# Decode attention of the latent layer: earlier softmax maximum for the last sequence, placed in another PSUM tile

A Trainium2 kernel in raw Bass, reviewed for correctness before it was run.

## The reference

~~~python
import jax, jax.numpy as jnp
from jax import lax
import numpy as np
D_MODEL = 1024
BATCH = 1
SEQ = 512
DEPTH = 2
DEC_BATCH = 8
DEC_SEQ = 1
PAST_LEN = 4096
PAGE_SIZE = 128
N_AB = (DEPTH + 1) // 2
N_C = DEPTH // 2
EPS = 1e-6
D_A = D_MODEL // 2
CONV_W = 31
H_B = 4
D_BV = D_MODEL // 2
D_BK = D_BV // 2
DK_B = D_BK // H_B
DV_B = D_BV // H_B
GATE_RANK = 16
GATE_TAU = 16.0
GLA_CHUNK = 64
D_IN_AB = 2 * D_A + 2 * D_BK + 2 * D_BV + GATE_RANK
H_C = 16
D_NOPE = 64
D_ROPE = 32
D_V = 64
R_Q = 384
R_KV = 256
D_IN_C = R_Q + R_KV + D_ROPE
ROPE_BASE = 10000.0
MLA_SCALE = (D_NOPE + D_ROPE) ** -0.5
Q_BLOCK = 128
H_P = 8
N_KEYS = 128
N_EXPERTS = N_KEYS * N_KEYS
D_KEY = 256
D_HALF = D_KEY // 2
TOPK = 16
PEER_BLOCK = 128
kernel_name = 'hybrid_conv_gla_mla_peer_step'
def rms_norm(x, g):
    xf = x.astype(jnp.float32)
    y = xf * lax.rsqrt(jnp.mean(xf * xf, axis=-1, keepdims=True) + EPS)
    return (y * g.astype(jnp.float32)).astype(x.dtype)
def layer_norm(x, g, b):
    xf = x.astype(jnp.float32)
    mu = jnp.mean(xf, axis=-1, keepdims=True)
    xc = xf - mu
    y = xc * lax.rsqrt(jnp.mean(xc * xc, axis=-1, keepdims=True) + EPS)
    return (y * g.astype(jnp.float32) + b.astype(jnp.float32)).astype(x.dtype)
def rope(x, pos):
    half = D_ROPE // 2
    inv = jnp.power(ROPE_BASE, -jnp.arange(half, dtype=jnp.float32) / half)
    ang = pos.astype(jnp.float32)[:, None] * inv[None, :]
    shape = (ang.shape[0],) + (1,) * (x.ndim - 3) + (half,)
    cos = jnp.cos(ang).reshape(shape)
    sin = jnp.sin(ang).reshape(shape)
    xf = x.astype(jnp.float32)
    x1, x2 = xf[..., :half], xf[..., half:]
    return jnp.concatenate([x1 * cos - x2 * sin, x1 * sin + x2 * cos], axis=-1).astype(x.dtype)
def gla_scan(q, k, v, log_a, s0):
    B, T, H, _ = q.shape
    DV = v.shape[-1]
    c = min(GLA_CHUNK, T)
    nc = -(-T // c)
    pad = nc * c - T
    def chunks(a):
        a = jnp.pad(a.astype(jnp.float32), ((0, 0), (0, pad), (0, 0), (0, 0)))
        return jnp.moveaxis(a.reshape(B, nc, c, H, a.shape[-1]), 1, 0)
    idx = jnp.arange(c)
    causal = (idx[:, None] >= idx[None, :])[None, :, :, None, None]
    def step(s, inp):
        qc, kc, vc, gc = inp
        b = jnp.cumsum(gc, axis=1)
        o_inter = jnp.einsum('bihk,bhkv->bihv', qc * jnp.exp(b), s)
        decay = jnp.exp(jnp.where(causal, b[:, :, None] - b[:, None, :], -jnp.inf))
        attn = jnp.einsum('bihk,bijhk->bhij', qc, decay * kc[:, None])
        o_intra = jnp.einsum('bhij,bjhv->bihv', attn, vc)
        b_end = b[:, -1]
        s_new = jnp.exp(b_end)[..., None] * s + jnp.einsum(
            'bjhk,bjhv->bhkv', kc * jnp.exp(b_end[:, None] - b), vc)
        return s_new, o_inter + o_intra
    s_fin, o = lax.scan(step, s0.astype(jnp.float32),
                        (chunks(q), chunks(k), chunks(v), chunks(log_a)))
    o = jnp.moveaxis(o, 0, 1).reshape(B, nc * c, H, DV)[:, :T]
    return o, s_fin
def even_layer(x, conv_buf, s0, norm_g, w_in, conv_w, conv_b, ln_g, ln_b,
               w_gate, b_gate, head_g, w_out):
    B, T, _ = x.shape
    z = rms_norm(x, norm_g) @ w_in
    offs = [D_A, 2 * D_A, 2 * D_A + D_BK, 2 * D_A + 2 * D_BK,
            2 * D_A + 2 * D_BK + D_BV, 2 * D_A + 2 * D_BK + 2 * D_BV]
    a_val, a_gate, q, k, v, r, g_low = jnp.split(z, offs, axis=-1)
    u = a_val * jax.nn.sigmoid(a_gate)
    ubuf = jnp.concatenate([conv_buf.astype(u.dtype), u], axis=1)
    c = lax.conv_general_dilated(ubuf, conv_w.astype(u.dtype)[:, None, :], (1,), 'VALID',
                                 dimension_numbers=('NWC', 'WIO', 'NWC'),
                                 feature_group_count=D_A) + conv_b
    a_out = jax.nn.silu(layer_norm(c, ln_g, ln_b))
    new_buf = ubuf[:, ubuf.shape[1] - (CONV_W - 1):]
    log_a = jax.nn.log_sigmoid((g_low @ w_gate + b_gate).astype(jnp.float32)) / GATE_TAU
    o, s_new = gla_scan(q.reshape(B, T, H_B, DK_B) * DK_B ** -0.5,
                        k.reshape(B, T, H_B, DK_B),
                        v.reshape(B, T, H_B, DV_B),
                        log_a.reshape(B, T, H_B, DK_B), s0)
    b_out = rms_norm(o, head_g).astype(x.dtype).reshape(B, T, D_BV) * jax.nn.silu(r)
    y = jnp.concatenate([a_out, b_out], axis=-1) @ w_out
    return x + y, new_buf, s_new.astype(x.dtype)
def mla_attend(q_lat, q_pe, ckv, kpe, ckv_past, kpe_past):
    B, T, H, R = q_lat.shape
    qb = min(Q_BLOCK, T)
    nb = -(-T // qb)
    pad = nb * qb - T
    def blocks(a):
        a = jnp.pad(a, ((0, 0), (0, pad)) + ((0, 0),) * (a.ndim - 2))
        return jnp.moveaxis(a.reshape((B, nb, qb) + a.shape[2:]), 1, 0)
    starts = jnp.arange(nb, dtype=jnp.int32) * qb
    kidx = jnp.arange(T, dtype=jnp.int32)
    def block(args):
        ql, qp, start = args
        qidx = start + jnp.arange(qb, dtype=jnp.int32)
        s = (jnp.einsum('bqhr,bkr->bhqk', ql, ckv)
             + jnp.einsum('bqhd,bkd->bhqk', qp, kpe)).astype(jnp.float32) * MLA_SCALE
        s = jnp.where(kidx[None, :] <= qidx[:, None], s, -jnp.inf)
        if ckv_past is None:
            p = jax.nn.softmax(s, axis=-1).astype(ckv.dtype)
            return jnp.einsum('bhqk,bkr->bqhr', p, ckv)
        sp = (jnp.einsum('bqhr,bkr->bhqk', ql, ckv_past)
              + jnp.einsum('bqhd,bkd->bhqk', qp, kpe_past)).astype(jnp.float32) * MLA_SCALE
        p = jax.nn.softmax(jnp.concatenate([sp, s], axis=-1), axis=-1).astype(ckv.dtype)
        n_past = ckv_past.shape[1]
        return (jnp.einsum('bhqk,bkr->bqhr', p[..., :n_past], ckv_past)
                + jnp.einsum('bhqk,bkr->bqhr', p[..., n_past:], ckv))
    o = lax.map(block, (blocks(q_lat), blocks(q_pe), starts))
    return jnp.moveaxis(o, 0, 1).reshape(B, nb * qb, H, R)[:, :T]
def odd_layer(x, pos, ckv_past, kpe_past, norm_g, w_in, q_norm_g, kv_norm_g,
              w_q_b, w_uk, w_uv, w_out):
    B, T, _ = x.shape
    z = rms_norm(x, norm_g) @ w_in
    c_q, c_kv, k_pe = jnp.split(z, [R_Q, R_Q + R_KV], axis=-1)
    q = (rms_norm(c_q, q_norm_g) @ w_q_b).reshape(B, T, H_C, D_NOPE + D_ROPE)
    q_nope = q[..., :D_NOPE]
    q_pe = rope(q[..., D_NOPE:], pos)
    ckv = rms_norm(c_kv, kv_norm_g)
    kpe = rope(k_pe, pos)
    q_lat = jnp.einsum('bthn,rhn->bthr', q_nope, w_uk)
    o_lat = mla_attend(q_lat, q_pe, ckv, kpe, ckv_past, kpe_past)
    o = jnp.einsum('bthr,rhv->bthv', o_lat, w_uv).reshape(B, T, H_C * D_V)
    return x + o @ w_out, ckv, kpe
def peer(h, w_q, sub_keys, u_tab, v_tab):
    lead = h.shape[:-1]
    xf = h.reshape(-1, D_MODEL)
    n = xf.shape[0]
    q = (xf @ w_q).reshape(n, H_P, 2, D_HALF)
    s = jnp.einsum('nhcd,hckd->nhck', q, sub_keys).astype(jnp.float32)
    s_top, i_top = lax.top_k(s, TOPK)
    cand = (s_top[:, :, 0, :, None] + s_top[:, :, 1, None, :]).reshape(n, H_P, TOPK * TOPK)
    c_top, c_idx = lax.top_k(cand, TOPK)
    i1 = jnp.take_along_axis(i_top[:, :, 0], c_idx // TOPK, axis=-1)
    i2 = jnp.take_along_axis(i_top[:, :, 1], c_idx % TOPK, axis=-1)
    ids = i1 * N_KEYS + i2
    gates = jax.nn.softmax(c_top, axis=-1).astype(h.dtype)
    blk = min(PEER_BLOCK, n)
    nb = -(-n // blk)
    pad = nb * blk - n
    def blocks(a):
        a = jnp.pad(a, ((0, pad),) + ((0, 0),) * (a.ndim - 1))
        return a.reshape((nb, blk) + a.shape[1:])
    def block(args):
        xb, ib, gb = args
        act = jax.nn.gelu(jnp.einsum('td,thkd->thk', xb, u_tab[ib]), approximate=False) * gb
        return jnp.einsum('thk,thkd->td', act, v_tab[ib])
    out = lax.map(block, (blocks(xf), blocks(ids), blocks(gates)))
    return out.reshape(nb * blk, D_MODEL)[:n].reshape(lead + (D_MODEL,))
def setup_inputs(seed: int = 0) -> dict:
    key = jax.random.key(seed)
    keys = list(jax.random.split(key, 48))
    def nrm(shape, scale):
        return jax.random.normal(keys.pop(), shape, jnp.float32) * scale
    def gain(shape):
        return 1.0 + nrm(shape, 0.02)
    n_pages = PAST_LEN // PAGE_SIZE
    n_used = DEC_BATCH * n_pages
    n_pool = n_used + max(1, n_used // 4)
    page_table = jax.random.permutation(keys.pop(), n_pool)[:n_used].reshape(
        DEC_BATCH, n_pages).astype(jnp.int32)
    return {
        'x_prompt': nrm((BATCH, SEQ, D_MODEL), 1.0),
        'x_sample': nrm((DEC_BATCH, DEC_SEQ, D_MODEL), 1.0),
        'cache_ckv': nrm((N_C, n_pool, PAGE_SIZE, R_KV), 1.0),
        'cache_kpe': nrm((N_C, n_pool, PAGE_SIZE, D_ROPE), 1.0),
        'state_conv': nrm((N_AB, DEC_BATCH, CONV_W - 1, D_A), 0.5),
        'state_gla': nrm((N_AB, DEC_BATCH, H_B, DK_B, DV_B), 0.5),
        'page_table': page_table,
        'ab_norm': gain((N_AB, D_MODEL)),
        'ab_w_in': nrm((N_AB, D_MODEL, D_IN_AB), D_MODEL ** -0.5),
        'conv_w': nrm((N_AB, CONV_W, D_A), CONV_W ** -0.5),
        'conv_b': nrm((N_AB, D_A), 0.02),
        'conv_ln_g': gain((N_AB, D_A)),
        'conv_ln_b': nrm((N_AB, D_A), 0.02),
        'gla_w_gate': nrm((N_AB, GATE_RANK, D_BK), GATE_RANK ** -0.5),
        'gla_b_gate': nrm((N_AB, D_BK), 0.1),
        'gla_head_g': gain((N_AB, DV_B)),
        'ab_w_out': nrm((N_AB, D_A + D_BV, D_MODEL), (D_A + D_BV) ** -0.5),
        'c_norm': gain((N_C, D_MODEL)),
        'c_w_in': nrm((N_C, D_MODEL, D_IN_C), D_MODEL ** -0.5),
        'c_q_norm': gain((N_C, R_Q)),
        'c_kv_norm': gain((N_C, R_KV)),
        'c_w_q_b': nrm((N_C, R_Q, H_C * (D_NOPE + D_ROPE)), R_Q ** -0.5),
        'c_w_uk': nrm((N_C, R_KV, H_C, D_NOPE), R_KV ** -0.5),
        'c_w_uv': nrm((N_C, R_KV, H_C, D_V), R_KV ** -0.5),
        'c_w_out': nrm((N_C, H_C * D_V, D_MODEL), (H_C * D_V) ** -0.5),
        'ffn_norm': gain((DEPTH, D_MODEL)),
        'peer_w_q': nrm((DEPTH, D_MODEL, H_P * D_KEY), D_MODEL ** -0.5),
        'peer_keys': nrm((DEPTH, H_P, 2, N_KEYS, D_HALF), D_HALF ** -0.5),
        'peer_u': nrm((DEPTH, N_EXPERTS, D_MODEL), D_MODEL ** -0.5),
        'peer_v': nrm((DEPTH, N_EXPERTS, D_MODEL), (H_P * TOPK) ** -0.5),
        'final_norm': gain((D_MODEL,)),
    }
def reference(x_prompt, x_sample, cache_ckv, cache_kpe, state_conv, state_gla, page_table,
              ab_norm, ab_w_in, conv_w, conv_b, conv_ln_g, conv_ln_b, gla_w_gate, gla_b_gate,
              gla_head_g, ab_w_out, c_norm, c_w_in, c_q_norm, c_kv_norm, c_w_q_b, c_w_uk,
              c_w_uv, c_w_out, ffn_norm, peer_w_q, peer_keys, peer_u, peer_v, final_norm):
    xp, xs = x_prompt, x_sample
    bp, tp = xp.shape[0], xp.shape[1]
    bs, ts = xs.shape[0], xs.shape[1]
    pos_p = jnp.arange(tp, dtype=jnp.int32)
    pos_s = PAST_LEN + jnp.arange(ts, dtype=jnp.int32)
    ckv_p, kpe_p, ckv_s, kpe_s = [], [], [], []
    conv_p, conv_s, gla_p, gla_s = [], [], [], []
    for l in range(DEPTH):
        j = l // 2
        if l % 2 == 0:
            prm = (ab_norm[j], ab_w_in[j], conv_w[j], conv_b[j], conv_ln_g[j], conv_ln_b[j],
                   gla_w_gate[j], gla_b_gate[j], gla_head_g[j], ab_w_out[j])
            zero_buf = jnp.zeros((bp, CONV_W - 1, D_A), xp.dtype)
            zero_s = jnp.zeros((bp, H_B, DK_B, DV_B), xp.dtype)
            xp, cb, sb = even_layer(xp, zero_buf, zero_s, *prm)
            conv_p.append(cb)
            gla_p.append(sb)
            xs, cb, sb = even_layer(xs, state_conv[j], state_gla[j], *prm)
            conv_s.append(cb)
            gla_s.append(sb)
        else:
            prm = (c_norm[j], c_w_in[j], c_q_norm[j], c_kv_norm[j], c_w_q_b[j],
                   c_w_uk[j], c_w_uv[j], c_w_out[j])
            xp, ck, kp = odd_layer(xp, pos_p, None, None, *prm)
            ckv_p.append(ck)
            kpe_p.append(kp)
            ckv_past = cache_ckv[j][page_table].reshape(bs, -1, R_KV)
            kpe_past = cache_kpe[j][page_table].reshape(bs, -1, D_ROPE)
            xs, ck, kp = odd_layer(xs, pos_s, ckv_past, kpe_past, *prm)
            ckv_s.append(ck)
            kpe_s.append(kp)
        xp = xp + peer(rms_norm(xp, ffn_norm[l]), peer_w_q[l], peer_keys[l], peer_u[l], peer_v[l])
        xs = xs + peer(rms_norm(xs, ffn_norm[l]), peer_w_q[l], peer_keys[l], peer_u[l], peer_v[l])
    y_prompt = rms_norm(xp, final_norm)
    y_sample = rms_norm(xs, final_norm)
    return (y_prompt, y_sample,
            jnp.stack(ckv_p), jnp.stack(kpe_p), jnp.stack(ckv_s), jnp.stack(kpe_s),
            jnp.stack(conv_p), jnp.stack(conv_s), jnp.stack(gla_p), jnp.stack(gla_s))
_drawn_inputs = setup_inputs
def setup_inputs(seed=0):
    import zlib
    import numpy as np
    out = dict(_drawn_inputs(seed))
    spreads = {}
    factors = {'cache_kpe': 4.465,
     'conv_ln_g': 5.049,
     'conv_ln_b': 5.49,
     'gla_head_g': 6.041,
     'c_q_norm': 8.0,
     'c_kv_norm': 2.782,
     'ffn_norm': 6.445,
     'final_norm': 2.873}
    for name, (base, spread) in spreads.items():
        noise = np.random.default_rng([zlib.crc32(name.encode()), seed]).standard_normal(out[name].shape)
        drawn = base * np.exp(spread * noise) if base else spread * noise
        out[name] = __import__('jax').numpy.asarray(drawn.astype(out[name].dtype))
    for name, factor in factors.items():
        out[name] = (out[name] * factor).astype(out[name].dtype)
    return out
~~~

## The kernel before

This version passed the check below.

Parts that the change does not touch are left out, as marked.

~~~python
from contextlib import ExitStack
import itertools
import numpy as np
import concourse.bass as bass
from concourse import mybir
F32 = mybir.dt.float32
I32 = mybir.dt.int32
U32 = mybir.dt.uint32
ALU = mybir.AluOpType
ACT = mybir.ActivationFunctionType
AX = mybir.AxisListType
D_MODEL, SEQ, DEC_BATCH, PAST_LEN, PAGE = 1024, 512, 8, 4096, 128
EPS = 1e-6
D_A, CONV_W, H_B, D_BV, D_BK, DK_B, DV_B, GATE_RANK = 512, 31, 4, 512, 256, 64, 128, 16
GATE_TAU = 16.0
D_IN_AB = 2 * D_A + 2 * D_BK + 2 * D_BV + GATE_RANK
H_C, D_NOPE, D_ROPE, D_V, R_Q, R_KV = 16, 64, 32, 64, 384, 256
D_IN_C = R_Q + R_KV + D_ROPE
ROPE_BASE = 10000.0
MLA_SCALE = (D_NOPE + D_ROPE) ** -0.5
H_P, N_KEYS, D_KEY, D_HALF, TOPK = 8, 128, 256, 128, 16
N_EXPERTS = N_KEYS * N_KEYS
KC = D_MODEL // 128
TOK = SEQ + DEC_BATCH
NT = SEQ // 128
PAD = CONV_W - 1
NEG_MASK = -1.0e30
LEVELS = 7
NP = PAST_LEN // PAGE
# ... lines 30 to 35 left out
def signals(nc, ctx, prefix):
# ... lines 37 to 40 left out
    def sem(name):
        made.append(nc.alloc_semaphore(prefix + name))
# ... lines 43 to 45 left out
GLOW_AT = 2 * D_A + 2 * D_BK + 2 * D_BV - GATE_RANK
K_AT, Q_AT, V_AT = 2 * D_A + D_BK, 2 * D_A, 2 * D_A + 2 * D_BK
PADDED = SEQ + 32
def even_layer(nc, w, out, ident, x_sb):
    with ExitStack() as ctx:
        def sb(name, shape, dt=F32):
            return ctx.enter_context(nc.sbuf_tensor("a_" + name, shape, dt))
# ... lines 53 to 119 left out
        ps = [ctx.enter_context(nc.psum_tensor(f"a_ps{i}", [128, 1024], F32)) for i in range(4)]
# ... lines 121 to 157 left out
        N_SMALL = 6
# ... lines 159 to 359 left out
        def _(dve):
# ... lines 361 to 538 left out
            dve.wait_ge(ubuf_mul, 4)
            step(nc.vector.tensor_reduce(conv[:, :, SEQ:TOK], ubuf[:], AX.X, ALU.add))
            nc.vector.tensor_tensor(conv[:, :, SEQ:TOK], conv[:, :, SEQ:TOK], bc(chan[:, 0, :].unsqueeze(2), [128, 4, DEC_BATCH]), ALU.add).then_inc(conv_smp, 1)
            dve.wait_ge(hroot_ready, NT + 1)
# ... lines 543 to 563 left out
        def _(pe):
# ... lines 565 to 593 left out
            def log_gates(g):
                for b in range(2):
                    last = nc.tensor.matmul(ps[2 + g][:, 512 * b:512 * b + half], w_gate[:, 128 * g:128 * g + 128], glow[:, half_of(b)], start=True, stop=True)
                last.then_inc(la_ps, 1)
            def gate(c):
# ... lines 599 to 636 left out
            def level(l):
# ... lines 638 to 643 left out
                for cp in range(2):
# ... lines 645 to 647 left out
                    for c in (2 * cp, 2 * cp + 1):
                        for h in range(H_B):
                            rows = slice(64 * (h % 2), 64 * (h % 2) + 64)
                            last = nc.tensor.matmul(by_head(i % 2, c, h), k_[rows, h // 2, 128 * c:128 * c + 128],
                                                    q_[rows, h // 2, 128 * c:128 * c + 128], start=True, stop=True)
                    last.then_inc(lev_ps, 1)
            def turn_keys():
# ... lines 655 to 660 left out
                for h in range(H_B):
                    rows = slice(64 * (h % 2), 64 * (h % 2) + 64)
                    last = nc.tensor.matmul(ps[1][32 * h:32 * h + 32, 0:DK_B], kT[rows, h // 2, SEQ:PADDED], ident[rows, rows], start=True, stop=True)
                last.then_inc(kdt_ps, 1)
            def key_values(c):
# ... lines 666 to 670 left out
                for g in range(2):
                    last = nc.tensor.matmul(kv_bank(c)[:, 256 * g:256 * g + 256], kDT(c, g), v[:, c, 256 * g:256 * g + 256], start=True, stop=True)
                last.then_inc(kv_ps, 1)
            def outputs(t):
# ... lines 675 to 678 left out
                for h in range(H_B):
                    rows = slice(64 * (h % 2), 64 * (h % 2) + 64)
                    last = nc.tensor.matmul(o_head(t, h), attn[:, t // 2, h % 2, t % 2, 128 * (h // 2):128 * (h // 2) + 128], v[:, t, 128 * h:128 * h + 128], start=True, stop=(t == 0))
                    if t:
                        last = nc.tensor.matmul(o_head(t, h), qB[rows, h // 2, 128 * t:128 * t + 128], state(t, h // 2, rows), start=False, stop=True)
                last.then_inc(o_ps, 1)
            def b_transposed(t):
# ... lines 686 to 702 left out
            def sample_outer(g):
# ... lines 704 to 709 left out
                for b in range(2):
                    for h in (2 * g, 2 * g + 1):
                        at, rows = slice(32 * h, 32 * h + DEC_BATCH), slice(64 * (h % 2), 64 * (h % 2) + 64)
                        last = nc.tensor.matmul(ps[2 + g][rows, 512 * b:512 * b + 512], k_rows[at, :],
                                                vblk[at, 4 * b:4 * b + 4, :].rearrange("p b v -> p (b v)"), start=True, stop=True)
                last.then_inc(skv_ps, 1)
            def sample_read():
# ... lines 717 to 830 left out
RING = 8
GROUP = 2
GROUPS = TOPK // GROUP
NEG = -3.0e38
NW = NT * H_P
AHEAD = 2
SMP_AT = NW - H_P
TILE_ENDS = tuple(H_P * t + H_P - AHEAD - 1 for t in range(NT - 1))
END_ORDER = (0, 1, 2, NT, 3)
SMP_NORM, SMP_FIRST, SMP_SECOND, SMP_ROUTE = 16, 18, 19, 20
def peer_layer(nc, w, layer, ident, x_sb, out=None):
    with ExitStack() as ctx:
        def sb(name, shape, dt=F32):
            return ctx.enter_context(nc.sbuf_tensor(f"p{layer}_{name}", shape, dt))
        def psum(name, shape):
            return ctx.enter_context(nc.psum_tensor(f"p{layer}_{name}", shape, F32))
# ... lines 847 to 898 left out
        acc = [psum("acc0", [128, D_MODEL]), psum("acc1", [128, D_MODEL])]
        turn = psum("turn", [128, D_MODEL])
        q_bank = psum("q_bank", [128, 512])
        s_bank = psum("s_bank", [128, 512])
# ... lines 903 to 915 left out
        R_STEPS = 18
# ... lines 917 to 919 left out
        SMP_SLOT = TOPK * SMP_AT
        def route_no(m):
            return m + (m >= SMP_ROUTE + AHEAD)
        SMP_ROUTE_NO = SMP_ROUTE + AHEAD
# ... lines 924 to 973 left out
        def _(act):
# ... lines 975 to 983 left out
            def xT_out(t):
                act.wait_ge(xT_ps, t + 1)
                nc.scalar.copy(xT[:], turn[:, :].rearrange("p (k n) -> p k n", k=KC)).then_inc(xT_ready, 1)
            def smp_mean_square():
                act.wait_ge(xn_ready, SMP_NORM // H_P + 1)
# ... lines 989 to 991 left out
            def smp_xT_out():
                act.wait_ge(smp_xT_ps, 1)
                act.wait_ge(zeroed, 2)
                src = turn[:, :].rearrange("p (k n) -> p k n", k=KC)[:, :, 0:DEC_BATCH]
                for u in range(2):
                    for twin in range(2):
                        at = DEC_BATCH * u + 16 * twin
                        nc.scalar.copy(xT_smp[:, u, :, at:at + DEC_BATCH], src).then_inc(smp_xT, 1)
            def smp_spread_out():
                act.wait_ge(smp_spread, 1)
                nc.scalar.copy(x_smp[:], turn[:, :]).then_inc(smp_full, 1)
            def q_out(i):
                act.wait_ge(q_ps, i + 1)
# ... lines 1005 to 1117 left out
        def _(dve):
# ... lines 1119 to 1125 left out
            def first_tile():
# ... lines 1127 to 1129 left out
                dve.wait_ge(col_in, 16)
                nc.vector.tensor_tensor(xT[:], turn[:, :].rearrange("p (k n) -> p k n", k=KC), bc(gain_col[:].unsqueeze(2), [128, KC, 128]), ALU.mult).then_inc(xT_ready, 1)
                dve.wait_ge(inv_ready, 1)
                dve.wait_ge(gain_in, 16)
# ... lines 1134 to 1140 left out
            def first8(r, src):
                for c in range(2):
                    nc.vector.max(top[:, c, 0:8], src[:, c, :]).then_inc(rt, 1)
                for c in range(2):
                    dve.wait_ge(rt, r * R_STEPS + 1 + c)
# ... lines 1146 to 1148 left out
            def next8(r):
                for c in range(2):
                    dve.wait_ge(rt, r * R_STEPS + 5 + c)
                    nc.vector.max(top[:, c, 8:16], s2[:, c, :]).then_inc(rt, 1)
                for c in range(2):
                    dve.wait_ge(rt, r * R_STEPS + 7 + c)
                    nc.vector.max_index(topi[:, c, 8:16], top[:, c, 8:16], s2[:, c, :]).then_inc(rt, 1)
            def pairs(r, early_ids=None):
# ... lines 1157 to 1159 left out
                dve.wait_ge(rt, r * R_STEPS + 11)
                nc.vector.max(best[:, 0:8], cand[:]).then_inc(rt, 1)
                dve.wait_ge(rt, r * R_STEPS + 13)
                cflat, c2flat = cand[:].rearrange("p a b -> p (a b)"), cand2[:].rearrange("p a b -> p (a b)")
# ... lines 1164 to 1168 left out
                dve.wait_ge(rt, r * R_STEPS + 15)
                nc.vector.max(best[:, 8:16], c2flat).then_inc(rt, 1)
                dve.wait_ge(rt, r * R_STEPS + 16)
                nc.vector.max_index(besti[:, 8:16], best[:, 8:16], c2flat).then_inc(rt, 1)
                nc.vector.tensor_scalar(rel[:], best[:], best[:, 0:1], None, ALU.subtract).then_inc(rel_ready, 1)
            def lookup_first(dst):
# ... lines 1175 to 1185 left out
                dve.wait_ge(early, 4)
                nc.vector.tensor_reduce(sel[:, :, at], hit[:, :, at, :], AX.X, ALU.add).then_inc(early, 1)
                dve.wait_ge(early, 5)
                nc.vector.scalar_tensor_tensor(out=dst[:, at], in0=sel[:, 0, at], scalar=float(N_KEYS), in1=sel[:, 1, at], op0=ALU.mult, op1=ALU.add).then_inc(routed_early, 1)
            def lookup_second(dst):
# ... lines 1191 to 1201 left out
                dve.wait_ge(looked, 3)
                nc.vector.tensor_reduce(sel[:, :, at], hit[:, :, at, :], AX.X, ALU.add).then_inc(looked, 1)
                dve.wait_ge(looked, 4)
                nc.vector.scalar_tensor_tensor(out=dst[:, at], in0=sel[:, 0, at], scalar=float(N_KEYS), in1=sel[:, 1, at], op0=ALU.mult, op1=ALU.add).then_inc(routed, 1)
            def lookup(r, dst):
# ... lines 1207 to 1216 left out
                dve.wait_ge(looked, 4 * r + 3)
                nc.vector.tensor_reduce(sel[:].rearrange("p c k -> p (c k)"), hit[:].rearrange("p c k j -> p (c k) j"), AX.X, ALU.add).then_inc(looked, 1)
                dve.wait_ge(looked, 4 * r + 4)
                nc.vector.scalar_tensor_tensor(out=dst, in0=sel[:, 0, :], scalar=float(N_KEYS), in1=sel[:, 1, :], op0=ALU.mult, op1=ALU.add).then_inc(routed, 1)
# ... lines 1221 to 1329 left out
        def _(pe):
            def transpose_x(t):
# ... lines 1332 to 1337 left out
                for k in range(KC):
                    last = nc.tensor.transpose(turn[:, 128 * k:128 * k + 128], src[:, 128 * k:128 * k + 128], ident[:])
                last.then_inc(xT_ps, 1)
            def smp_transpose_x():
                pe.wait_ge(smp_x, 1)
                pe.wait_ge(xT_ready, SMP_NORM // H_P + 1)
                for k in range(KC):
                    last = nc.tensor.transpose(turn[:, 128 * k:128 * k + DEC_BATCH], x_smp[0:DEC_BATCH, 128 * k:128 * k + 128], ident[0:DEC_BATCH, 0:DEC_BATCH])
                last.then_inc(smp_xT_ps, 1)
            def smp_spread_x():
                pe.wait_ge(smp_xT, 4)
                for b in range(2):
                    last = nc.tensor.matmul(turn[:, 512 * b:512 * b + 512], spread[:], x_smp[0:DEC_BATCH, 512 * b:512 * b + 512], start=True, stop=True)
                last.then_inc(smp_spread, 1)
            def queries(m):
# ... lines 1353 to 1372 left out
            def scores(m):
# ... lines 1374 to 1381 left out
                for c in range(2):
                    at = N_KEYS * (2 * h + c)
                    last = nc.tensor.matmul(s_bank[:, 128 * c:128 * c + 128], qT[:, c, :], keysT[:, at:at + N_KEYS], start=True, stop=True)
                last.then_inc(s_ps, 1)
            def smp_scores():
# ... lines 1387 to 1443 left out
def latent_projections(nc, w, out, ident, x_sb, smp):
    with ExitStack() as ctx:
        def sb(name, shape, dt=F32):
            return ctx.enter_context(nc.sbuf_tensor("c_" + name, shape, dt))
        sem = signals(nc, ctx, "c_")
        N_IN = KC * D_IN_C
        NU = H_C * NT
# ... lines 1451 to 1467 left out
        NB = DEC_BATCH * PAST_PIECES
# ... lines 1469 to 1487 left out
        P_STRIDE = SEQ - 128
        P_ROWS = P_STRIDE * (NT - 1) + SEQ
# ... lines 1490 to 1499 left out
        ps = [ctx.enter_context(nc.psum_tensor(f"c_ps{i}", [128, 1024], F32)) for i in range(4)]
# ... lines 1501 to 1516 left out
        N_SMALL = 7
# ... lines 1518 to 1766 left out
        def _(pe):
# ... lines 1768 to 1840 left out
            def scores(i):
# ... lines 1842 to 1850 left out
                keys = 128 * (t + 1)
                nc.tensor.matmul(s_at[i % 4][:, 0:keys], qT[:, h % 3, cols_of(t)], kT[:, h, 0:keys], start=True, stop=True).then_inc(s_ps, 1)
            def turn_weights(i):
                pe.wait_ge(p_ready, i + 1)
# ... lines 1855 to 1872 left out
            pe.wait_ge(table_ready, 1)
            nc.tensor.matmul(ps[0][:, 0:NB], spread, table_f, start=True, stop=True).then_inc(ids_ps, 1)
            pe.wait_ge(ids_ready, 1)
            project(0)
# ... lines 1877 to 1925 left out
def latent_sample(nc, w, ident, x_sb, smp):
    B, NQ = DEC_BATCH, 4
    BUFS, KEYS_8, PIECES = PAST_BUFS, PAST_PIECE, PAST_PIECES
    G = NP // NQ
    M = 2 * H_C
    KEYS = NQ * 128
    TURNS = G // 2 + 2
    HALF = G // 2
    with ExitStack() as ctx:
        def sb(name, shape, dt=F32):
            return ctx.enter_context(nc.sbuf_tensor("d_" + name, shape, dt))
# ... lines 1937 to 1942 left out
        fold_h = sb("fold_h", [128, H_C])
        one = sb("one", [1, 1])
        past, past_in = smp["past"][:].rearrange("p (b g r) -> p b g r", b=BUFS, g=PIECES), smp["past_in"]
        def latent(b, slot, c=None):
            at, n = (R_KV * (slot % KEYS_8), R_KV) if c is None else (R_KV * (slot % KEYS_8) + 128 * c, 128)
            return past[:, b % BUFS, slot // KEYS_8, at:at + n]
        W_OUT_IN = (B - 3) % BUFS
# ... lines 1950 to 1954 left out
        self_s = sb("self_s", [128, B, B])
        ckvT = sb("ckvT", [128, HALF, 2, KEYS])
        turned_c = sb("turned_c", [128, TURNED_BUFS, KEYS_8, R_KV + D_ROPE])
        kpeT = sb("kpeT", [128, HALF, 128])
        sc = sb("sc", [128, 2 * KEYS])
        self_e = sb("self_e", [128, 128])
        pT = sb("pT", [128, G, 128])
        self_pT = sb("self_pT", [128, M])
        m1 = sb("m1", [128, 2])
        mx = sb("mx", [1, M])
        nmx = sb("nmx", [1, 4, M])
        nbias = sb("nbias", [128, 1])
        sums = sb("sums", [128, 3])
        total = sb("total", [128, 1])
        inv = sb("inv", [128, 1])
        o_n = sb("o_n", [128, R_KV])
        olT = sb("olT", [128, 2, H_C, B])
        oT = sb("oT", [128, KC, B])
        y_row = sc[0:B, :]
        turn = [ctx.enter_context(nc.psum_tensor(f"d_turn{i}", [128, 1024], F32)) for i in range(2)]
        s_bank = ctx.enter_context(nc.psum_tensor("d_s", [128, 2 * KEYS], F32))
        m_bank = ctx.enter_context(nc.psum_tensor("d_m", [128, 512], F32))
        o_bank = ctx.enter_context(nc.psum_tensor("d_o", [128, 2 * R_KV], F32))
        m1_row, bias_col, total_cols = m_bank[0:1, 0:128], m_bank[:, 128:129], m_bank[:, 132:135]
        fold_out, self_turned = m_bank[:, 192:192 + 2 * H_C], m_bank[:, 256:384]
        def group(j):
            return slice(M * j, M * j + M)
        def buf(g):
            return ckvT[:, g]
        def turned_slots(b, j, c):
            piece = 2 * b + j // 2
            by_slot = turned_c[:, piece % TURNED_BUFS, :, 0:R_KV].rearrange("p g (c s q) -> p c s g q", c=2, s=KEYS_8)
            return by_slot[:, c, NQ * (j % 2):NQ * (j % 2) + NQ]
        def turned_rope(b, j):
            at = R_KV + 16 * (j % 2)
            return turned_c[:, (2 * b + j // 2) % TURNED_BUFS, :, at:at + 16]
        uk_in, fold_in, uv_in, wout_in, consts = sem("uk_in"), sem("fold_in"), sem("uv_in"), sem("wout_in"), sem("consts")
        qnT_ps, qnT_ready, ql_ps, ql_ready, qp_ps, qp_ready, self_ps, self_ready = (sem(n) for n in (
            "qnT_ps", "qnT_ready", "ql_ps", "ql_ready", "qp_ps", "qp_ready", "self_ps", "self_ready"))
        turn_ps, turn_act, turn_dve, s_ps = sem("turn_ps"), sem("turn_act"), sem("turn_dve"), sem("s_ps")
        max_ready, m1_ready, m1T_ps, mx_ready, nmx_ready, bias_ps, bias_ready, e_ready, self_e_ready = (sem(n) for n in (
            "max_ready", "m1_ready", "m1T_ps", "mx_ready", "nmx_ready", "bias_ps", "bias_ready", "e_ready", "self_e_ready"))
        self_turn_ps, self_pT_ready, total_ps, total_ready, inv_ready, o_ps, o_used, fold_ps, olT_ready = (sem(n) for n in (
            "self_turn_ps", "self_pT_ready", "total_ps", "total_ready", "inv_ready", "o_ps", "o_used", "fold_ps", "olT_ready"))
# ... lines 1999 to 2001 left out
        KPE, PT, LAST = 0, 5, 0
        GROUP_TURN = (1, 2, 3, 4)
        def turn_count(i, b, half):
            return (2 * HALF + 3) * b - 2 * (b > 0) + (1 + half * (b == B) if i == KPE else 2 * i + half)
        def turned(i, b, half=1):
            if i % 2 == 0:
                return turn_dve, 5 * b + (1 if i == KPE else i + half)
            return turn_act, 6 * b - 2 * (b > 0) + i + half
        def bank(i, half):
            return turn[i % 2][:, KEYS * half:KEYS * half + KEYS]
        def weights_use(b):
            return (PT, b + 1) if b + 1 < B else (LAST, B)
# ... lines 2014 to 2036 left out
        def _(pool):
            nc.gpsimd.memset(one[:], 1.0).then_inc(consts, 1)
            nc.gpsimd.memset(self_s[:], NEG_MASK).then_inc(consts, 1)
            nc.gpsimd.memset(self_e[:], 0.0).then_inc(consts, 1)
# ... lines 2041 to 2057 left out
        def _(act):
            act.wait_ge(qnT_ps, 1)
            for odd in range(2):
                rows = slice(64 * odd, 64 * odd + 64)
                nc.scalar.copy(qnT[rows].rearrange("p (i j) b -> p i j b", j=2),
                               turn[1][rows, 512:1024].rearrange("p (i j o n) -> p o i j n", i=4, j=2, o=2)[:, odd, :, :, 0:B]).then_inc(qnT_ready, 1)
            def latent_queries_out():
                act.wait_ge(ql_ps, 1)
                for twin in range(2):
                    for odd in range(2):
                        nc.scalar.copy(qlT[:, :, :, H_C * twin:H_C * twin + H_C].rearrange("p c b (a o) -> p o c a b", o=2)[:, odd],
                                       s_bank[:, 512 * odd:512 * odd + 128].rearrange("p (c a b) -> p c a b", c=2, a=8)).then_inc(ql_ready, 1)
                act.wait_ge(consts, 3)
            def page_out(b, g):
                for half in range(2):
                    act.wait_ge(turn_ps, turn_count(GROUP_TURN[g], b, half))
                    nc.scalar.copy(buf(g)[:, half, :], bank(1, half)).then_inc(turn_act, 1)
            def exps(b):
                act.wait_ge(bias_ps, b + 1)
                nc.scalar.copy(nbias[:], bias_col).then_inc(bias_ready, 1)
                act.wait_ge(bias_ready, b + 1)
                if b:
                    act.wait_ge(total_ps, b)
                    act.wait_ge(self_turn_ps, b)
                    act.wait_ge(turn_ps, turn_count(*weights_use(b - 1), 1))
                for half in range(2):
                    at = slice(KEYS * half, KEYS * half + KEYS)
                    nc.scalar.activation(sc[:, at], s_bank[:, at], ACT.Exp, bias=nbias[:], scale=MLA_SCALE, accum_out=sums[:, half:half + 1]).then_inc(e_ready, 1)
                nc.scalar.activation(self_e[:, 0:B], self_s[:, b, :], ACT.Exp, bias=nbias[:], scale=MLA_SCALE, accum_out=sums[:, 2:3]).then_inc(self_e_ready, 1)
            def weights_out(b):
                for half in range(2):
                    act.wait_ge(turn_ps, turn_count(*weights_use(b), half))
                    nc.scalar.copy(pT[:, NQ * half:NQ * half + NQ, :].rearrange("p g n -> p (g n)"), bank(1, half)).then_inc(turn_act, 1)
                act.wait_ge(self_turn_ps, b + 1)
                nc.scalar.copy(self_pT[:], self_turned[:, 0:M]).then_inc(self_pT_ready, 1)
# ... lines 2093 to 2106 left out
            for j in range(4):
                nc.scalar.copy(y_row[:, 256 * j:256 * j + 256], turn[0][32 * j:32 * j + B, 0:256]).then_inc(y_rows, 1)
        @block.vector
        def _(dve):
            dve.wait_ge(qp_ps, 1)
            src = turn[1][:, 0:512].rearrange("p (h n) -> p n h", h=H_C)[:, 0:B]
            for twin in range(2):
                at = slice(H_C * twin, H_C * twin + H_C)
# ... lines 2115 to 2122 left out
                dve.wait_ge(turn_ps, turn_count(KPE, b, 0))
                nc.vector.tensor_copy(kpeT[:].rearrange("p g n -> p (g n)"), bank(0, 0)).then_inc(turn_dve, 1)
            def page_out(b, g):
                for half in range(2):
                    dve.wait_ge(turn_ps, turn_count(GROUP_TURN[g], b, half))
                    nc.vector.tensor_copy(buf(g)[:, half, :], bank(0, half)).then_inc(turn_dve, 1)
            def partial_max(b):
                dve.wait_ge(s_ps, 2 * (b + 1))
                nc.vector.tensor_reduce(m1[:, 0:1], s_bank[:, :], AX.X, ALU.max).then_inc(max_ready, 1)
                dve.wait_ge(max_ready, b + 1)
                if b:
                    dve.wait_ge(m1T_ps, b)
                nc.vector.tensor_tensor(m1[:, 1:2], m1[:, 0:1], self_s[:, b, b:b + 1], ALU.max).then_inc(m1_ready, 1)
            def largest(b):
                dve.wait_ge(m1T_ps, b + 1)
                nc.vector.tensor_reduce(mx[:], m1_row.rearrange("p (j h) -> p h j", j=4), AX.X, ALU.max).then_inc(mx_ready, 1)
                dve.wait_ge(mx_ready, b + 1)
                if b:
                    dve.wait_ge(bias_ps, b)
                nc.vector.tensor_scalar(nmx[:], bc(mx[:].unsqueeze(1), [1, 4, M]), -MLA_SCALE, None, ALU.mult).then_inc(nmx_ready, 1)
            def normed(b):
                dve.wait_ge(total_ps, b + 1)
                nc.vector.tensor_reduce(total[:], total_cols, AX.X, ALU.add).then_inc(total_ready, 1)
                dve.wait_ge(total_ready, b + 1)
                nc.vector.reciprocal(inv[:], total[:]).then_inc(inv_ready, 1)
                dve.wait_ge(inv_ready, b + 1)
                dve.wait_ge(o_ps, b + 1)
                if b:
                    dve.wait_ge(fold_ps, b)
                nc.vector.tensor_scalar(o_n[:], o_bank[:, 0:R_KV], inv[:], None, ALU.mult).then_inc(o_used, 1)
            def folded(b):
                dve.wait_ge(fold_ps, b + 1)
                nc.vector.tensor_copy(olT[:, :, :, b], fold_out.rearrange("p (c h) -> p c h", c=2)).then_inc(olT_ready, 1)
            for b in range(B):
                rope_out(b)
                if b >= 2:
                    folded(b - 2)
                if b:
                    largest(b - 1)
                page_out(b, 1)
                page_out(b, 3)
                if b == 0:
                    self_out()
                partial_max(b)
                if b:
                    normed(b - 1)
            folded(B - 2)
            largest(B - 1)
            normed(B - 1)
            folded(B - 1)
            for n in range(2):
                dve.wait_ge(y_rows, 2 * n + 2)
                at = slice(512 * n, 512 * n + 512)
                nc.vector.tensor_tensor(x_sb[0:B, NT, at], x_sb[0:B, NT, at], y_row[:, at], ALU.add).then_inc(y_used, 1)
        @block.tensor
        def _(pe):
            for i in range(4):
                last = nc.tensor.transpose(turn[1][:, 512 + 128 * i:512 + 128 * i + 128], smp["qn2"][:, i].rearrange("p o n -> p (o n)"), ident[:])
            last.then_inc(qnT_ps, 1)
            for i in range(4):
                last = nc.tensor.transpose(turn[1][:, 128 * i:128 * i + 128], smp["qp4"][:, i].rearrange("p r d -> p (r d)"), ident[:])
            last.then_inc(qp_ps, 1)
            def latent_queries():
                pe.wait_ge(uk_in, 16)
                for h in range(H_C):
                    rows = slice(64 * (h % 2), 64 * (h % 2) + 64)
                    for c in range(2):
                        at = 512 * (h % 2) + 64 * c + 8 * (h // 2)
                        last = nc.tensor.matmul(s_bank[:, at:at + 8], w_ukT[rows, h // 2, 128 * c:128 * c + 128], qnT[rows, h // 2, :], start=True, stop=True)
                last.then_inc(ql_ps, 1)
            def self_scores():
                pe.wait_ge(ql_ready, 4)
                for b in range(B):
                    dst = m_bank[0:M, b:b + 1]
                    for c in range(2):
                        nc.tensor.matmul(dst, qlT[:, c, b, :], smp["ckvT"][:, c, b:b + 1], start=(c == 0), stop=False)
                    last = nc.tensor.matmul(dst, qp_self[:, b, :], smp["kpeT"][:, b:b + 1], start=False, stop=True)
                last.then_inc(self_ps, 1)
            def turn_free(i, b, half):
# ... lines 2202 to 2208 left out
            def turn_rope(b):
                turn_free(KPE, b, 0)
                for g in range(NQ):
                    if g % 2 == 0:
                        pe.wait_ge(past_in[b % BUFS][g // 2], 16 * (b // BUFS + 1))
                    at = KEYS_8 * R_KV + 128 * (g % 2)
                    last = nc.tensor.transpose(turn[0][:, 128 * g:128 * g + 128], past[:, b % BUFS, g // 2, at:at + 128], ident[:])
                last.then_inc(turn_ps, 1)
            def turn_pages(b, g):
                i = GROUP_TURN[g]
                for c in range(2):
                    turn_free(i, b, c)
                    for a in range(NQ):
                        last = nc.tensor.transpose(turn[i % 2][:, KEYS * c + 128 * a:KEYS * c + 128 * a + 128], latent(b, NQ * g + a, c), ident[:])
                    last.then_inc(turn_ps, 1)
            def scores(b, half):
# ... lines 2225 to 2236 left out
                        if half == 0:
                            nc.tensor.matmul(dst, qlT[:, c, b, :], buf(j)[:, c, :], start=(c == 0), stop=False)
                        else:
                            nc.tensor.matmul(dst.rearrange("h (s g q) -> h s g q", s=NQ, g=KEYS_8), qlT[:, c, b, :], turned_slots(b, j, c), start=(c == 0), stop=False)
                for a in range(NQ):
                    for j in range(4):
                        at = KEYS * half + 128 * a
                        dst = s_bank[group(j), at:at + 128]
                        if half == 0:
                            last = nc.tensor.matmul(dst, qpT[:, b, a, :], kpeT[:, j, :], start=False, stop=(a == NQ - 1))
                        else:
                            last = nc.tensor.matmul(dst.rearrange("h (g q) -> h g q", g=KEYS_8), qpT[:, b, a, :], turned_rope(b, j), start=False, stop=(a == NQ - 1))
                last.then_inc(s_ps, 1)
            def turn_max(b):
                pe.wait_ge(m1_ready, b + 1)
                if b:
                    pe.wait_ge(olT_ready, b)
                nc.tensor.transpose(m1_row, m1[:, 1:2], ident[:]).then_inc(m1T_ps, 1)
            def spread_max(b):
                pe.wait_ge(nmx_ready, b + 1)
                if b:
                    pe.wait_ge(bias_ready, b)
                nc.tensor.matmul(bias_col, nmx[:].rearrange("p j h -> p (j h)"), one[:], start=True, stop=True).then_inc(bias_ps, 1)
            def turn_weights(b):
                for half in range(2):
                    pe.wait_ge(e_ready, 2 * b + 1 + half)
                    turn_free(*((PT, b + 1) if b + 1 < B else (1, B)), half)
                    for q in range(NQ * half, NQ * half + NQ):
                        last = nc.tensor.transpose(turn[1][:, 128 * q:128 * q + 128], sc[:, 128 * q:128 * q + 128], ident[:])
                    last.then_inc(turn_ps, 1)
                pe.wait_ge(self_e_ready, b + 1)
                if b:
                    pe.wait_ge(self_pT_ready, b)
                nc.tensor.transpose(self_turned, self_e[:], ident[:]).then_inc(self_turn_ps, 1)
            def total_sums(b):
                pe.wait_ge(self_pT_ready, b + 1)
                if b == 0:
                    pe.wait_ge(fold_in, 32)
                nc.tensor.matmul(total_cols, fold[:], sums[:], start=True, stop=True).then_inc(total_ps, 1)
            def weighted(b):
                for piece in range(2, PIECES):
                    pe.wait_ge(past_in[b % BUFS][piece], 16 * (b // BUFS + 1))
                pe.wait_ge(*weights_turned(b))
                pe.wait_ge(self_pT_ready, b + 1)
                if b:
                    pe.wait_ge(o_used, b)
                for q in range(G):
                    for j in range(4):
                        slot = NQ * (4 * (q // 4) + j) + q % 4
                        nc.tensor.matmul(o_bank[group(j), 0:R_KV], pT[:, q, group(j)], latent(b, slot), start=(q == 0), stop=(q == G - 1 and j > 0))
                nc.tensor.matmul(o_bank[group(0), 0:R_KV], self_pT[:], smp_rows(b), start=False, stop=True).then_inc(o_ps, 1)
            def smp_rows(b):
                return smp["ckv"][:]
            def fold_heads(b):
                pe.wait_ge(o_used, b + 1)
                if b:
                    pe.wait_ge(olT_ready, b)
                for c in range(2):
                    last = nc.tensor.matmul(fold_out[:, H_C * c:H_C * c + H_C], o_n[:, 128 * c:128 * c + 128], fold_h[:], start=True, stop=True)
                last.then_inc(fold_ps, 1)
            for b in range(B):
                turn_rope(b)
                if b == 0:
                    pe.wait_ge(qnT_ready, 2)
                    pe.wait_ge(qp_ready, 4)
                if b >= 2:
# ... lines 2303 to 2309 left out
                if b:
                    turn_max(b - 1)
                turn_pages(b, 1)
                if b:
                    spread_max(b - 1)
                turn_pages(b, 2)
                if b == 0:
                    self_scores()
                turn_pages(b, 3)
                scores(b, 0)
                if b:
                    turn_weights(b - 1)
                scores(b, 1)
                if b:
                    total_sums(b - 1)
                    weighted(b - 1)
            fold_heads(B - 2)
            turn_max(B - 1)
            spread_max(B - 1)
            turn_weights(B - 1)
            total_sums(B - 1)
            weighted(B - 1)
            fold_heads(B - 1)
            pe.wait_ge(olT_ready, B)
            pe.wait_ge(uv_in, 16)
            for h in range(H_C):
                rows = slice(64 * (h % 2), 64 * (h % 2) + 64)
                for c in range(2):
                    last = nc.tensor.matmul(m_bank[rows, 8 * (h // 2):8 * (h // 2) + 8], w_uv[:, c, 64 * h:64 * h + 64], olT[:, c, h, :], start=(c == 0), stop=(c == 1))
            last.then_inc(oT_ps, 1)
            pe.wait_ge(oT_ready, 1)
            pe.wait_ge(wout_in, 16)
            for k in range(KC):
                for j in range(4):
                    last = nc.tensor.matmul(turn[0][32 * j:32 * j + B, 0:256], oT[:, k, :], w_out[:, k, 256 * j:256 * j + 256], start=(k == 0), stop=(k == KC - 1))
            last.then_inc(y_ps, 1)
PAST_BUFS, PAST_PIECE, PAST_PIECES = 3, 8, NP // 8
TURNED_BUFS = 3
ROW = PAST_PIECE * (R_KV + D_ROPE)
def sample_buffers(nc, ctx):
    def sb(name, shape, dt=F32):
        return ctx.enter_context(nc.sbuf_tensor("smp_" + name, shape, dt))
# ... lines 2352 to 2356 left out
def constants():
# ... lines 2358 to 2370 left out
    s = np.ascontiguousarray(np.concatenate([-sin, sin], axis=2)[:, 0:NT].transpose(2, 1, 0)).reshape(D_ROPE, SEQ)
    one = np.ones((D_ROPE, SEQ), np.float32)
    return {"cos2": np.concatenate([cos, cos], axis=2), "sin2": np.concatenate([-sin, sin], axis=2),
            "causal": np.concatenate([np.zeros((128, SEQ - 128)), np.where(p[None, :] <= p[:, None], 0.0, NEG_MASK)], axis=1).astype(np.float32),
            "turn_q": np.stack([np.concatenate([one, one, c, s]), np.concatenate([c, s, one, one])], axis=1),
            "four": (p[:, None] // D_ROPE == np.arange(4)[None, :]).astype(np.float32),
            "ident": np.eye(128, dtype=np.float32),
# ... lines 2378 to 2380 left out
            "own_col32": np.tile(np.eye(DEC_BATCH, 32, dtype=np.float32)[None], (128, 1, 1)),
            "iota16": np.tile(np.arange(TOPK, dtype=np.float32), (128, 1)),
# ... lines 2383 to 2426 left out
def program(nc, w, out):
    with ExitStack() as ctx:
        ident = ctx.enter_context(nc.sbuf_tensor("ident", [128, 128], F32))
        x_sb = ctx.enter_context(nc.sbuf_tensor("x_sb", [128, NT + 1, D_MODEL], F32))
# ... lines 2431 to 2437 left out
_USED = ['ab_norm_cols', 'ab_w_in', 'ab_w_out', 'c_kv_norm', 'c_norm_cols', 'c_w_in', 'c_w_out', 'c_w_uk', 'c_w_uv', 'cache_rows', 'cache_turned', 'causal', 'chan_cols', 'conv_w_cols', 'cos2', 'ffn_norm', 'ffn_norm_cols', 'final_norm', 'fold', 'fold_h', 'four', 'gate_b_cols', 'gla_head_g', 'gate_rows', 'ident', 'iota16', 'keysT', 'lane', 'level_masks', 'low_half', 'own_col32', 'own_row', 'own_row32', 'page_cols', 'peer_uv0', 'peer_uv1', 'q_norm_cols', 'sin2', 'sixteenth', 'spread', 'spread8', 'state_conv', 'state_conv_cols', 'state_gla', 'turn_q', 'turned_pages', 'w_q_heads', 'w_qx', 'w_ukT', 'x_prompt', 'x_sample']
_OUTS = {"y_prompt": (1, SEQ, D_MODEL), "y_sample": (DEC_BATCH, 1, D_MODEL),
# ... lines 2440 to 2443 left out
def kernel(**inputs):
# ... lines 2445 to 2451 left out
    w = {n: nc.dram_tensor("in_" + n, a.shape, _mybir.dt.from_np(a.dtype), kind="ExternalInput").ap() for n, a in arrays.items()}
    out = {n: nc.dram_tensor("out_" + n, shape, F32, kind="ExternalOutput").ap() for n, shape in _OUTS.items()}
# ... lines 2454 to 2457 left out
~~~

## The change

For the last decode sequence, the cross-partition maximum and its bias used to wait until the previous sequence's heads were folded, because they share `m_bank`. The change puts that sequence's transposed maxima and bias column in `turn[0]`, which the page transposes no longer need by then. `turn_max(B - 1)` is issued halfway through `weighted(B - 2)`, and `spread_max(B - 1)` directly after it. VectorE runs `largest(B - 1)` before `normed(B - 2)`, so the exponentials of the last sequence can start while the previous one is normalised and folded.

~~~diff
--- before.py
+++ after.py
@@ -1978,8 +1978,12 @@
         m1_row, bias_col, total_cols = m_bank[0:1, 0:128], m_bank[:, 128:129], m_bank[:, 132:135]
         fold_out, self_turned = m_bank[:, 192:192 + 2 * H_C], m_bank[:, 256:384]
         def group(j):
             return slice(M * j, M * j + M)
+        def max_row(b):
+            return m1_row if b < B - 1 else turn[0][0:1, 0:128]
+        def max_bias(b):
+            return bias_col if b < B - 1 else turn[0][:, 128:129]
         def buf(g):
             return ckvT[:, g]
         def turned_slots(b, j, c):
             piece = 2 * b + j // 2
@@ -2073,9 +2077,9 @@
                     act.wait_ge(turn_ps, turn_count(GROUP_TURN[g], b, half))
                     nc.scalar.copy(buf(g)[:, half, :], bank(1, half)).then_inc(turn_act, 1)
             def exps(b):
                 act.wait_ge(bias_ps, b + 1)
-                nc.scalar.copy(nbias[:], bias_col).then_inc(bias_ready, 1)
+                nc.scalar.copy(nbias[:], max_bias(b)).then_inc(bias_ready, 1)
                 act.wait_ge(bias_ready, b + 1)
                 if b:
                     act.wait_ge(total_ps, b)
                     act.wait_ge(self_turn_ps, b)
@@ -2134,9 +2138,9 @@
                     dve.wait_ge(m1T_ps, b)
                 nc.vector.tensor_tensor(m1[:, 1:2], m1[:, 0:1], self_s[:, b, b:b + 1], ALU.max).then_inc(m1_ready, 1)
             def largest(b):
                 dve.wait_ge(m1T_ps, b + 1)
-                nc.vector.tensor_reduce(mx[:], m1_row.rearrange("p (j h) -> p h j", j=4), AX.X, ALU.max).then_inc(mx_ready, 1)
+                nc.vector.tensor_reduce(mx[:], max_row(b).rearrange("p (j h) -> p h j", j=4), AX.X, ALU.max).then_inc(mx_ready, 1)
                 dve.wait_ge(mx_ready, b + 1)
                 if b:
                     dve.wait_ge(bias_ps, b)
                 nc.vector.tensor_scalar(nmx[:], bc(mx[:].unsqueeze(1), [1, 4, M]), -MLA_SCALE, None, ALU.mult).then_inc(nmx_ready, 1)
@@ -2163,12 +2167,13 @@
                 page_out(b, 3)
                 if b == 0:
                     self_out()
                 partial_max(b)
+                if b == B - 1:
+                    largest(b)
                 if b:
                     normed(b - 1)
             folded(B - 2)
-            largest(B - 1)
             normed(B - 1)
             folded(B - 1)
             for n in range(2):
                 dve.wait_ge(y_rows, 2 * n + 2)
@@ -2248,16 +2253,16 @@
                             last = nc.tensor.matmul(dst.rearrange("h (g q) -> h g q", g=KEYS_8), qpT[:, b, a, :], turned_rope(b, j), start=False, stop=(a == NQ - 1))
                 last.then_inc(s_ps, 1)
             def turn_max(b):
                 pe.wait_ge(m1_ready, b + 1)
-                if b:
+                if 0 < b < B - 1:
                     pe.wait_ge(olT_ready, b)
-                nc.tensor.transpose(m1_row, m1[:, 1:2], ident[:]).then_inc(m1T_ps, 1)
+                nc.tensor.transpose(max_row(b), m1[:, 1:2], ident[:]).then_inc(m1T_ps, 1)
             def spread_max(b):
                 pe.wait_ge(nmx_ready, b + 1)
                 if b:
                     pe.wait_ge(bias_ready, b)
-                nc.tensor.matmul(bias_col, nmx[:].rearrange("p j h -> p (j h)"), one[:], start=True, stop=True).then_inc(bias_ps, 1)
+                nc.tensor.matmul(max_bias(b), nmx[:].rearrange("p j h -> p (j h)"), one[:], start=True, stop=True).then_inc(bias_ps, 1)
             def turn_weights(b):
                 for half in range(2):
                     pe.wait_ge(e_ready, 2 * b + 1 + half)
                     turn_free(*((PT, b + 1) if b + 1 < B else (1, B)), half)
@@ -2283,8 +2288,10 @@
                 for q in range(G):
                     for j in range(4):
                         slot = NQ * (4 * (q // 4) + j) + q % 4
                         nc.tensor.matmul(o_bank[group(j), 0:R_KV], pT[:, q, group(j)], latent(b, slot), start=(q == 0), stop=(q == G - 1 and j > 0))
+                    if b == B - 2 and q == HALF - 1:
+                        turn_max(B - 1)
                 nc.tensor.matmul(o_bank[group(0), 0:R_KV], self_pT[:], smp_rows(b), start=False, stop=True).then_inc(o_ps, 1)
             def smp_rows(b):
                 return smp["ckv"][:]
             def fold_heads(b):
@@ -2322,11 +2329,10 @@
                 scores(b, 1)
                 if b:
                     total_sums(b - 1)
                     weighted(b - 1)
+            spread_max(B - 1)
             fold_heads(B - 2)
-            turn_max(B - 1)
-            spread_max(B - 1)
             turn_weights(B - 1)
             total_sums(B - 1)
             weighted(B - 1)
             fold_heads(B - 1)
~~~

## The check

The check is the build for the chip, then a run in the instruction-level simulator with its race detector on. The run must end, and the outputs must be finite and agree with the reference within bounds. The ways it can end:

A. it passes
B. a data race: two accesses to the same memory (SBUF, PSUM or DRAM) that nothing orders, a PSUM bank conflict among them
C. a semaphore race: a wait that different increments can meet, or an increment or clear that is not ordered with a wait and can change what the wait sees
D. deadlock or hang: instructions wait on each other for ever, whether the build finds the cycle, the simulator stops, or the run times out
E. NaN or inf turns up in an output or on the way
F. wrong values: finite, but they differ from the reference by more than the check allows
G. a read of memory that was never written or still holds another tile's data, or an access out of bounds
H. the build refuses the kernel: no space, an operand or instruction that the hardware rules do not allow, or a check of the builder such as low-precision accumulation
I. the chip stops the program with an error

## The review, before the run

B = 8, G = 8, HALF = 4. The last sequence is b = 7 and the previous one is b = 6.

**New home in `turn[0]`: safe.**
- Both new slices lie in the first bank of `turn[0]`. Its last earlier use is `turn_pages(7, 3)` half 0, read by VectorE's `page_out(7, 3)`.
- `turn_max(7)` waits `m1_ready` >= 8. VectorE posts that in `partial_max(7)`, after those copies.
- VectorE reads the row in `largest(7)`. `spread_max(7)` waits `nmx_ready` >= 8 before writing the bias into the same bank.
- ScalarE reads the bias after `bias_ps` >= 8. The output projection, which reuses the bank, comes after `e_ready`.

**Counts and deadlock: safe.**
- `turn_max(7)` needs `m1_ready` 8, which needs `s_ps` 16 and `m1T_ps` 7. PE has issued both by then.
- `largest(7)` needs `m1T_ps` 8, issued at q = 3 of `weighted(6)`, and `bias_ps` 7.
- `normed(6)` follows `largest(7)` on VectorE and needs `total_ps` 7 and `o_ps` 7. Nothing in `weighted(6)` waits on `normed(6)`.
- `fold_heads(6)` then gets `o_used` 7. Each semaphore keeps one producing engine and its old total.

**Accumulation: safe.** The transpose inside `weighted(6)` writes a different bank from `o_bank`, so the open groups keep their bits.

**SBUF reuse: safe.**
- `nmx` is guarded by `bias_ps` 7, `sums` by `total_ps` 7, and `self_e` by `self_turn_ps` 7.
- `sc` is guarded by the `turn_ps` wait in `exps`.
- `pT` and `self_pT` are rewritten only after `turn_weights(7)`, which follows `weighted(6)` on PE.

**`m_bank` after the move: not closed.**
- `m_bank` is [128, 512] fp32, exactly one 2 KiB bank. It holds `total_cols`, `fold_out` (192:224) and `self_turned` (256:384), the last two on all partitions.
- In the old tail, PE ran `fold_heads(6)`, then `turn_max(7)` with `pe.wait_ge(olT_ready, b)`, that is `olT_ready` >= 7. That wait held PE until VectorE's `folded(6)` had read `fold_out`. It also covered every later PE write to `m_bank`.
- In the new tail, PE runs `turn_max(7)`, `spread_max(7)`, `fold_heads(6)`, `turn_weights(7)`. The wait is now `if 0 < b < B - 1`, so it is gone for b = 7. `fold_heads(6)` itself only waits `olT_ready` >= 6.
- `turn_weights(7)` ends with `nc.tensor.transpose(self_turned, self_e[:], ident[:])`, a PE write to `m_bank`. Its waits are `e_ready` 15 and 16, `turn_free(1, B, half)`, `self_e_ready` 8 and `self_pT_ready` 7.
- `turn[1]` is drained by ScalarE, so all of these appear to be ScalarE signals. ScalarE's `exps(7)` starts from `bias_ps` 8, which depends on `largest(7)`. VectorE runs that before `normed(6)` and `folded(6)`.
- So no visible wait orders `folded(6)`, a VectorE read of `m_bank`, before the `self_turned` write. ScalarE's read in `weights_out(7)` and the PE write in `total_sums(7)` are equally unordered against it. The next `olT_ready` >= 7 wait is in `fold_heads(7)`, too late.
- The columns are disjoint, but the Trainium skill's PSUM page says two engines on one bank and quadrant collide whatever the columns.
- The rest of the code keeps to this. `total_sums` waits `self_pT_ready` although it does not read `self_pT`, and `turn_max` waited `olT_ready` although its row is not `fold_out`.

**Timing.** `folded(6)` would probably finish about 1 µs after `weighted(6)`. `self_turned` would come about 2 µs after it, behind two 512-wide exponentials. The values are then right, and a checker that needs real overlap in time would stay silent. One that works from ordering and banks reports the pair.

The place that deserves least trust is the `self_turned` transpose of `turn_weights(B - 1)` against `folded(B - 2)`. The repair is a wait on `olT_ready` >= B - 1 before that transpose.

Chances: A 0.30, B 0.61, C 0.02, D 0.03, E 0.01, F 0.01, G 0.01, H 0.01, I 0.00.

Forecast: B.

## The result

The version failed with a data race.

~~~text
PsumBankConflict: PSUM bank conflict (core 0): PE WRITE(d_m) and the earlier DVE READ(d_m) both use PSUM bank 6, partitions 0-31, and nothing orders them: the earlier instruction is DVE instruction #2665 and engine PE is only synchronized with DVE instructions through #2664. Two engines may not access one 2048-byte PSUM bank within the same 32-partition quadrant at the same time, reads included and whether or not their bytes overlap (here partitions 0-127 on DVE and 0-127 on PE): the bank is one single-ported RAM per partition and the hardware does not arbitrate. On trn2 the NEFF runs to completion and NRT reports TRAINIUM_NC_ERROR_TYPE_PSUM_COLLISION (NRT_EXEC_COMPLETED_WITH_ERR, code 1004), a colliding read can return corrupted data and a colliding Activation or DVE write is mostly dropped; measured for every pairing of a PE write, an Activation read or write and a DVE read or write in one block, clean across quadrants and across banks. Order the two with a semaphore wait, or put them on different banks. (neuron-cc's scheduler fences such pairs, in a pass concourse does not run; Tile serializes the accesses to each PSUM bank.)
Prior Instruction I-16604 : DVE TensorCopy wait:S[d_fold_ps]>=7 out=[dt.float32@d_olT_set+6:[[256, 128], [8, 32]]] in=[dt.float32@d_m_set+192:[[512, 128], [1, 32]]]  update:S[d_olT_ready]++1
Current Instruction I-17995 :  PE Matmult wait:S[d_self_pT_ready]>=7 out=[dt.float32@d_m_set+256:[[512, 128], [1, 128]]] in=[dt.float32@ident_set:[[128, 128], [1, 128]], dt.float32@d_self_e_set:[[128, 128], [1, 128]]] start_tensor_calc=True stop_tensor_calc=True is_transpose=True tile_size=(128, 128) tile_position=(0, 0)  update:S[d_self_turn_ps]++1
~~~

## The repair

A later version passed the same check. Against the failing version:

~~~diff
--- before.py
+++ after.py
@@ -2266,18 +2266,20 @@
                 for half in range(2):
                     pe.wait_ge(e_ready, 2 * b + 1 + half)
                     turn_free(*((PT, b + 1) if b + 1 < B else (1, B)), half)
                     for q in range(NQ * half, NQ * half + NQ):
                         last = nc.tensor.transpose(turn[1][:, 128 * q:128 * q + 128], sc[:, 128 * q:128 * q + 128], ident[:])
                     last.then_inc(turn_ps, 1)
                 pe.wait_ge(self_e_ready, b + 1)
                 if b:
                     pe.wait_ge(self_pT_ready, b)
+                if b == B - 1:
+                    pe.wait_ge(olT_ready, b)
                 nc.tensor.transpose(self_turned, self_e[:], ident[:]).then_inc(self_turn_ps, 1)
             def total_sums(b):
                 pe.wait_ge(self_pT_ready, b + 1)
                 if b == 0:
                     pe.wait_ge(fold_in, 32)
                 nc.tensor.matmul(total_cols, fold[:], sums[:], start=True, stop=True).then_inc(total_ps, 1)
             def weighted(b):
                 for piece in range(2, PIECES):
                     pe.wait_ge(past_in[b % BUFS][piece], 16 * (b // BUFS + 1))
~~~

## Why

`m_bank` is [128, 512] fp32, so it fills one 2 KiB PSUM bank. `fold_out` is columns 192 to 223, and `self_turned` is columns 256 to 383. Both span all 128 partitions.

**The pair in the message.** With B = 8 the two accesses can be counted out from their operands.
- The earlier instruction waits `d_fold_ps` >= 7, reads `d_m_set+192` and writes `d_olT_set+6`. That is `folded(6)`, called as `folded(B - 2)`: it waits `fold_ps` for `b + 1` and writes `olT[:, :, :, b]`.
- The later instruction waits `d_self_pT_ready` >= 7 and transposes `d_self_e_set` into `d_m_set+256`. That is `nc.tensor.transpose(self_turned, self_e[:], ident[:])` in `turn_weights(7)`.

**What ordered them before.** PE ran `fold_heads(6)`, then `turn_max(7)`, `spread_max(7)` and `turn_weights(7)`. Before its transpose, `turn_max(7)` ran `pe.wait_ge(olT_ready, b)`. `folded` increments `olT_ready` once per sequence, so the value 7 means that `folded(6)` is done. This wait guarded the row in `m_bank` and also, by program order, every later PE write to that bank. VectorE also ran `folded(6)` before `largest(7)`, so by VectorE's program order the `nmx_ready` >= 8 wait in `spread_max(7)` gave the same order a second time.

**What the change did.** These changes together removed the order.
- `max_row(7)` now lies in `turn[0]`, and the wait became `if 0 < b < B - 1:`.
- `turn_max(7)` now runs inside `weighted(6)`, and `spread_max(7)` runs before `fold_heads(6)`. On VectorE, `largest(7)` now runs before `normed(6)` and `folded(6)`, so the `nmx_ready` wait no longer covers `folded(6)`.
- Nothing replaced the wait between `fold_heads(6)` and `turn_weights(7)`.

Of PE's visible waits on VectorE, the furthest-reaching is then `o_used` >= 7 in `fold_heads(6)`. The final `tensor_scalar` of `normed(6)` meets it, and `folded(6)` is the next VectorE instruction. This fits "engine PE is only synchronized with DVE instructions through #2664" against the read at #2665.

The other visible waits of `turn_weights(7)` are `e_ready`, `self_e_ready` and `self_pT_ready`, all raised by ScalarE. By its printed waits, `exps(7)` depends on VectorE no further than `largest(7)`, which precedes `normed(6)` and `folded(6)`. The body of `turn_free` is left out, but the run shows that it adds no such order.

**The repair.** The lines `if b == B - 1:` and `pe.wait_ge(olT_ready, b)` before the transpose make PE wait for `olT_ready` >= 7, so for `folded(6)`. This is a real order between the read and the write and does not merely silence the check.

It also covers the later users of the bank. `weights_out(7)` reads after `self_turn_ps` >= 8, and `total_sums(7)` writes after `self_pT_ready` >= 8.

It closes no cycle. `folded(6)` needs `fold_heads(6)`, which stands before `turn_weights(7)` on PE and waits for `normed(6)` and `folded(5)`, both earlier on VectorE. The same wait put back in `turn_max(7)` would deadlock, by the code. `turn_max(7)` stands inside `weighted(6)`, ahead of `fold_heads(6)`, so PE would wait for a fold that it has yet to issue (not run).

The move to `turn[0]`, the early `turn_max(7)` inside open `o_bank` groups and the new place of `largest` stay unchanged in the version that passed. None of them needed repair in itself.

Earlier sequences keep the old wait. For example, `turn_max(6)` waits `olT_ready` >= 6, hence `folded(5)`, before `turn_weights(6)`.

The evidence does not settle whether the two accesses overlapped in time, or whether the failing version's values were right.

## On a chip

It can do harm: the Trainium skill's PSUM page says that two engines on one bank and 32-partition quadrant at once raise `PSUM_COLLISION` (status 1004), even on disjoint columns, and that a colliding read returns wrong data, which here could corrupt the entries of `olT` for sequence 6. Harm needs a real overlap in time. By the code, the exponentials of the last sequence stand between `spread_max(7)` and the transpose, so `folded(6)` may usually finish first, but nothing shown measures this.

## The review in hindsight

The review named the exact pair and the right letter, and its proposed repair is the wait that was later added. The deciding step was to list what else lives in `m_bank` and to ask what the dropped wait had covered besides the row: "It also covered every later PE write to `m_bank`." It then went through each wait of `turn_weights(7)` and traced it to ScalarE. From there it followed `exps(7)` back to `largest(7)`, ahead of `folded(6)` on VectorE.

The 0.30 left on A seems to rest on the timing paragraph. The figures there, about 1 µs and about 2 µs, are estimates that no run supports. The message's "nothing orders them" shows that the checker judged the order of the instructions. The wording "the last two on all partitions" is true, though `total_cols`, which is `m_bank[:, 132:135]`, spans all partitions too. Neither point changed the result.

## What to carry to other kernels

When a buffer moves to another bank and its wait is dropped or narrowed, list every later access to the old bank, by that engine and by those that wait on it, and find what orders each one now. A wait placed for one access often fences the following ones by program order alone. Check by PSUM bank and 32-partition quadrant, not by columns: two engines on disjoint columns of one bank and quadrant still conflict, reads included. Put the replacement wait before the first later access that needs the order, after the work it depends on has been issued.
